# A change to a kernel

A Trainium2 kernel in Tile. Each change is traced through the code before it is run; then its result is given, and at the end why.

## The inputs

From the reference program:

~~~python
D_MODEL = 1024
BATCH = 1
SEQ = 512
DEPTH = 2
N_MIXERS = 2
N_MLA_LAYERS = (DEPTH + 1) // 2
N_SGU_LAYERS = DEPTH // 2
MLA_HEADS = 8
QK_NOPE_DIM = 128
QK_ROPE_DIM = 64
QK_HEAD_DIM = QK_NOPE_DIM + QK_ROPE_DIM
V_HEAD_DIM = 128
Q_LORA_RANK = 256
KV_LORA_RANK = 128
ROPE_THETA = 10000.0
Q_BLOCK = 128
SGU_CHUNK = 128
SGU_WIDTH = 2 * D_MODEL
SGU_GROUPS = 8
SGU_GROUP_DIM = SGU_WIDTH // SGU_GROUPS
FFN_HIDDEN = 4 * D_MODEL
NORM_EPS = 1e-6
LN_EPS = 1e-5
kernel_name = "hybrid_mla_chunked_sgu_trunk"
_first_inputs = setup_inputs
_narrow_inputs = setup_inputs
~~~

The reference program's inputs, by name, type and shape:

~~~text
x: float32 [1, 512, 1024]
positions: int32 [1, 512]
norm_mix: float32 [2, 1024]
norm_ffn: float32 [2, 1024]
final_norm: float32 [1024]
mla_w_dkv: float32 [1, 1024, 448]
mla_q_norm: float32 [1, 256]
mla_kv_norm: float32 [1, 128]
mla_w_uq: float32 [1, 256, 1536]
mla_w_ukv: float32 [1, 128, 2048]
mla_w_o: float32 [1, 1024, 1024]
sgu_w_in: float32 [1, 1024, 4096]
sgu_ln_g: float32 [1, 2048]
sgu_ln_b: float32 [1, 2048]
sgu_w_spatial: float32 [1, 8, 128, 128]
sgu_b_spatial: float32 [1, 8, 128]
sgu_w_out: float32 [1, 2048, 1024]
ffn_w_up: float32 [2, 1024, 4096]
ffn_w_down: float32 [2, 4096, 1024]
~~~

## The kernel

This version passes the check below. Parts that the changes do not touch are left out, as marked.

~~~python
import math
from contextlib import ExitStack, contextmanager
from fractions import Fraction
import concourse.bass as bass
import concourse.tile as tile
from concourse import mybir
from concourse._compat import with_exitstack
from concourse.masks import make_identity
F32 = mybir.dt.float32
F32R = mybir.dt.float32r
I32 = mybir.dt.int32
AF = mybir.ActivationFunctionType
ALU = mybir.AluOpType
PSUM = bass.MemoryType.PSUM
P = 128
T = 512
NT = T // P
D = 1024
KD = D // P
NH = 8
RQ = 256
RKV = 128
SGW = 2048
EPS = 1e-6
# ... lines 25 to 32 left out
VECS = (
    ("norm_mix", 16), ("norm_ffn", 16), ("mla_q_norm", 2), ("mla_kv_norm", 1),
    ("sgu_ln_g", 16), ("sgu_ln_b", 16),
)
def _two_pi_pieces():
    x = 2 * Fraction("3.14159265358979323846264338327950288419716939937510582097494459")
    out = []
    for _ in range(5):
        q = Fraction(2) ** (math.floor(math.log2(float(x))) - 11)
        c = (x // q) * q
        out.append(float(c))
        x -= c
    return out
@with_exitstack
def trunk(ctx: ExitStack, tc: tile.TileContext, a):
    nc = tc.nc
# ... lines 49 to 55 stand in the diff
    def nm(s):
        count[0] += 1
# ... lines 58 to 65 stand in the diff
        kw = {} if bufs is None else {"bufs": bufs}
# ... lines 67 to 77 stand in the diff
        nc.scalar.copy(hl[0], src)
        low(eng or nc.vector, hl[1], src, hl[0])
        return hl
    edge = [None, None]
    def split_scaled(hl, src, g, square=None):
        h, l = hl
        edge[0] = nc.scalar.activation(h, src, AF.Copy, scale=g)
        if square is not None:
            nc.scalar.activation(square, src, AF.Square)
        edge[1] = nc.vector.scalar_tensor_tensor(
            out=l, in0=src, scalar=g, in1=h.bitcast(F32), op0=ALU.mult, op1=ALU.subtract
        )
        return hl
    @contextmanager
    def behind(ins):
        with tc.issue_after(ins[0].ins), tc.issue_after(ins[1].ins):
            yield
# ... lines 95 to 101 stand in the diff
        return w[r0 : r0 + rows, c0 : c0 + cols].rearrange("(k p) c -> p k c", p=P)
    @contextmanager
    def in_order():
        traced = nc.cur_bb.bb.instructions
        first = traced[-1] if len(traced) else None
        yield
        traced = list(nc.cur_bb.bb.instructions)
        at = 0 if first is None else next(
            k for k in reversed(range(len(traced))) if traced[k] is first
        ) + 1
        before = {}
# ... lines 113 to 128 left out
    ident = pers.tile([P, P], F32, name="ident")
    make_identity(nc, ident)
    ones = pers.tile([P, P], F32, name="ones")
    nc.vector.memset(ones, 1.0)
    ones_r = pers.tile([P, P], F32R, name="ones_r")
    nc.scalar.copy(ones_r, ones)
    mhalf = pers.tile([P, NT], F32, name="mhalf")
# ... lines 136 to 142 stand in the diff
    aab = pers.tile([P, NT, 32], F32, name="aab")
    G = pers.tile([P, nrow], F32, name="G")
    def gcol(key, k):
        return G[:, off[key] + k : off[key] + k + 1]
    def tok_sums(sq):
        st = psum()
        for i in range(NT):
            nc.tensor.matmul(
                st[:, i : i + 1], lhsT=sq[:, i * P : (i + 1) * P], rhs=ones[:, 0:1],
                start=True, stop=True,
            )
        return st[:, 0:NT]
    def inv_sqrt(v):
        r = small()
        nc.gpsimd.tensor_tensor(out=r, in0=v, in1=mhalf, op=ALU.pow)
        return r
    def diagonals(r):
        dg = tmp((P, NT, P))
        nc.vector.tensor_tensor(
            out=dg, in0=ident.unsqueeze(1).broadcast_to([P, NT, P]),
            in1=r.unsqueeze(2).broadcast_to([P, NT, P]), op=ALU.mult,
        )
        return dg.rearrange("p i q -> p (i q)")
    def row_form(dg, parts=False):
        ps = psum()
        if not parts:
            nc.tensor.matmul(ps, lhsT=ones, rhs=dg, start=True, stop=True)
        else:
# ... lines 171 to 208 stand in the diff
    gx = [None] * KD
    dkv = [None, None]
    cuts = (0, 1, 2, 4, 6, 8)
# ... lines 212 to 217 stand in the diff
    mask = latents.tile([P, T], F32, name="mask")
    with tc.tile_pool(name="start", bufs=1) as stp:
        rows = stp.tile([nrow, P], F32, name="rows")
        nc.sync.dma_start(rows, a["vecs"])
# ... lines 222 to 233 stand in the diff
            if c == 0:
                nc.sync.dma_start(posi, a["positions"].rearrange("b (i p) -> (b i) p", p=P))
                nc.sync.dma_start(invf, a["inv_freq"].partition_broadcast(P))
        posf = stp.tile([NT, P], F32, name="posf")
        def angles():
            def stile(s):
                return stp.tile([P, NT, 32], F32, tag="ang", name=nm(s), bufs=6)
            nc.gpsimd.tensor_tensor(
                out=ang, in0=pos.unsqueeze(2).broadcast_to([P, NT, 32]),
                in1=invf.unsqueeze(1).broadcast_to([P, NT, 32]), op=ALU.mult,
# ... lines 244 to 246 left out
            def rounded(q, step):
                k = stile("k")
                if step == 1.0:
                    ts(out=k, in0=q, scalar1=MAGIC, scalar2=None, op0=ALU.add)
                    ts(out=k, in0=k, scalar1=MAGIC, scalar2=None, op0=ALU.subtract)
                else:
                    ts(out=k, in0=q, scalar1=1.0 / step, scalar2=MAGIC, op0=ALU.mult, op1=ALU.add)
                    ts(out=k, in0=k, scalar1=MAGIC, scalar2=step, op0=ALU.subtract, op1=ALU.mult)
                return k
            q = stile("q")
            ts(out=q, in0=ang, scalar1=0.5 / math.pi, scalar2=None, op0=ALU.mult)
# ... lines 258 to 262 left out
            yield
            parts = []
# ... lines 265 to 267 left out
            ):
                part = stp.tile([P, NT, 32], F32, tag="part", name=nm("part"), bufs=13)
                nc.scalar.activation(part, k, AF.Copy, scale=C[c])
                parts.append(part)
            yield
            for part in parts:
                nc.gpsimd.tensor_sub(ang, ang, part)
            yield
            ts = nc.vector.tensor_scalar
            ts(out=q, in0=ang, scalar1=0.5 / math.pi, scalar2=None, op0=ALU.mult)
            yield
            k = stile("k")
            ts(out=k, in0=q, scalar1=MAGIC, scalar2=None, op0=ALU.add)
            yield
            ts(out=k, in0=k, scalar1=MAGIC, scalar2=None, op0=ALU.subtract)
            for c in range(3):
                yield
                nc.vector.scalar_tensor_tensor(
                    out=ang, in0=k, scalar=-C[c], in1=ang, op0=ALU.mult, op1=ALU.add
                )
            yield
            ts(out=ang, in0=ang, scalar1=3.1415925, scalar2=-3.1415925, op0=ALU.min, op1=ALU.max)
            yield
            nc.vector.scalar_tensor_tensor(
                out=aab, in0=ang, scalar=-1.0, in1=ang, op0=ALU.mult, op1=ALU.max
            )
# ... lines 294 to 310 stand in the diff
                dkv[b] = wtiles(4, 448)
            h, l = dkv[b]
            s = slice(k0, k0 + cuts[c + 1] - cuts[c])
            split((h[:, s, :], l[:, s, :]), draw[c])
        def dkv_mm(m, k, terms=None):
            if lat[m] is None:
                lat[m] = psum()
            h, l = dkv[k // 4]
            cs = slice(col[m], col[m] + P)
            mm3(
                lat[m], (h[:, k % 4, cs], l[:, k % 4, cs]), gx[k], k == 0, k == KD - 1,
                terms or (0, 1, 2),
            )
        sums = stp.tile([P, NC, NT], F32, name="sums")
        def x_squares(c):
            n = cuts[c + 1] - cuts[c]
# ... lines 327 to 333 stand in the diff
            for m in range(4):
                dkv_mm(m, k, terms)
        warm = psum()
        for _ in range(WARM):
            nc.tensor.transpose(warm[:, 0:P], ident, ident)
        gps = psum()
        nc.tensor.transpose(gps[:, 0:nrow], rows, ident[0:nrow, 0:nrow])
        pos = stp.tile([P, NT], F32, name="pos")
        with in_order():
# ... lines 343 to 350 left out
            pps = psum()
            nc.tensor.transpose(pps[:, 0:NT], posf, ident[0:NT, 0:NT])
# ... lines 353 to 358 left out
            turn = angles()
            next(turn)
            mms(0, (1, 2))
            x_tr(2)
            x_tr(3)
# ... lines 364 to 379 stand in the diff
                x_squares(c)
            mms(2)
            x_tr(6)
            x_tr(7)
# ... lines 384 to 391 stand in the diff
            m = small()
            nc.vector.tensor_reduce(
                out=m, in_=sums.rearrange("p c i -> p i c"), axis=mybir.AxisListType.X, op=ALU.add
            )
            nc.vector.tensor_scalar(
                out=m, in0=m, scalar1=1.0 / D, scalar2=EPS, op0=ALU.mult, op1=ALU.add
            )
            nc.gpsimd.tensor_tensor(out=rx, in0=m, in1=mhalf, op=ALU.pow)
            for _ in turn:
                pass
    with tc.tile_pool(name="att", bufs=1) as att:
# ... lines 403 to 409 stand in the diff
        def chained(sq, n, scale):
            st = tok_sums(sq)
            m = small()
            nc.vector.tensor_tensor(out=m, in0=st, in1=rx2, op=ALU.mult)
            nc.vector.tensor_scalar(
                out=m, in0=m, scalar1=1.0 / n, scalar2=EPS, op0=ALU.mult, op1=ALU.add
            )
            r = inv_sqrt(m)
            def rest():
                r2 = small()
                nc.vector.scalar_tensor_tensor(
                    out=r2, in0=r, scalar=scale, in1=rx, op0=ALU.mult, op1=ALU.mult
                )
                return r2
            return rest
        def rope(eng, src, n, cs, sn, dst, new=tmp):
            s4 = src.rearrange("p n (e f) -> p n e f", e=2)
            A, B = new((P, n, 2, 32)), new((P, n, 2, 32))
            eng.tensor_tensor(
                out=A, in0=s4, in1=cs.unsqueeze(2).broadcast_to([P, n, 2, 32]), op=ALU.mult
            )
            eng.tensor_tensor(
                out=B, in0=s4, in1=sn.unsqueeze(2).broadcast_to([P, n, 2, 32]), op=ALU.mult
            )
            eng.tensor_sub(dst[:, :, 0:32], A[:, :, 0, :], B[:, :, 1, :])
            eng.tensor_add(dst[:, :, 32:64], A[:, :, 1, :], B[:, :, 0, :])
        def stack():
            return att.tile([P, 4, 2, 64], F32R, tag="pt", name=nm("st"), bufs=10)
        qps = [None] * NT
        def q_rope_mm(i):
            qps[i] = psum()
            isl = slice(i * P, (i + 1) * P)
            for k in range(2):
                mm3(
                    qps[i], (cq[k][0][:, isl], cq[k][1][:, isl]),
# ... lines 445 to 449 left out
        def q_rope(i):
            if i < 2:
                eng, qs = nc.vector, qps[i].rearrange("p (h c) -> p h c", h=NH)
            else:
                eng, qs = nc.gpsimd, space[:, 0].rearrange("p (h c) -> p h c", h=NH)
# ... lines 455 to 465 left out
        def q_stack(i):
            qst[i] = []
            for hh in range(2):
                st = stack()
# ... lines 470 to 474 left out
        def q_rope_tr(i, hh):
# ... lines 476 to 481 left out
            for h4 in range(4):
                dst = qr[hh * 4 + h4][:, i * P : (i + 1) * P]
                src = ps[:, h4 * P : (h4 + 1) * P]
# ... lines 485 to 489 left out
        def query(h):
            ps = psum()
            cs = slice(h * P, (h + 1) * P)
# ... lines 493 to 499 left out
        def value_products(h, i2):
            ps = psum()
            for j in range(2):
                isl = slice((i2 * 2 + j) * P, (i2 * 2 + j + 1) * P)
# ... lines 504 to 507 left out
            return lambda: V.__setitem__((h // 2, i2), split(pair(gxp, "g"), ps))
# ... lines 509 to 512 left out
        def k_tile(shape=(P, NT, 64)):
            return att.tile(list(shape), F32, tag="kr", name=nm("kr"), bufs=4)
        def k_rope_tr():
            for v in range(2):
                ps = psum()
                for i in range(NT):
                    nc.tensor.transpose(
                        ps[:, i * P : (i + 1) * P],
                        krs[v][:, i].rearrange("p e f -> p (e f)").bitcast(F32), ident,
                    )
                t = att.tile([P, T], F32R, name=f"krT{v}")
                nc.scalar.copy(t, ps)
                krT2.append(t)
        with in_order():
            for k in range(4, KD):
                dkv_mm(2, k)
            sq_kv = tmp()
            nc.scalar.activation(sq_kv, lat[2], AF.Square)
            for k in range(4, KD):
                dkv_mm(0, k)
            sq_q = tmp()
            split_scaled(cq[0], lat[0], gcol("mla_q_norm", 0), sq_q)
            qrw = uq_part(128, 192)
            nc.scalar.activation(sin, ang, AF.Sin)
            nc.scalar.activation(cos, aab, AF.Sin, scale=-1.0, bias=halfpi)
            rx2 = small()
            nc.vector.tensor_mul(rx2, rx, rx)
            rkv = chained(sq_kv, RKV, 1.0)()
            dg = diagonals(rkv)
            for k in range(4, KD):
                dkv_mm(1, k)
            sq = tmp()
            split_scaled(cq[1], lat[1], gcol("mla_q_norm", 1), sq)
            nc.gpsimd.tensor_add(sq_q, sq_q, sq)
            qnw = uq_part(0, 128)
            for k in range(4, KD):
                dkv_mm(3, k)
# ... lines 550 to 567 stand in the diff
            kv_part(0, 2)
            q_rope_mm(0)
            q_rope(0)
            nrq = nrq_rest()
            rq = small()
            nc.gpsimd.tensor_scalar(
                out=rq, in0=nrq, scalar1=-1.0, scalar2=None, op0=ALU.mult
            )
            kps = psum()
            for i in range(NT):
                nc.tensor.transpose(kps[:, i * P : (i + 1) * P], krT[:, i * P : (i + 1) * P], ident)
# ... lines 579 to 581 left out
            nc.vector.tensor_tensor(
                out=kr, in0=kps.rearrange("p (i c) -> p i c", c=P)[:, :, 64:128],
                in1=rx.unsqueeze(2).broadcast_to([P, NT, 64]), op=ALU.mult,
# ... lines 585 to 589 left out
            krs = [stack() for _ in range(2)]
            for e in range(2):
                nc.scalar.copy(krs[0][:, :, e, :], kro)
            q_rope(1)
            for e in range(2):
                low(nc.vector, krs[1][:, :, e, :], kro, krs[0][:, :, 0, :])
# ... lines 596 to 612 left out
        def scores(h):
            sums, rs = small(), small()
# ... lines 615 to 621 left out
            for i in range(NT):
                n = (i + 1) * P
                isl = slice(i * P, (i + 1) * P)
# ... lines 625 to 633 left out
                nc.vector.tensor_tensor_reduce(
                    out=sm[:, 0:n], in0=s, in1=mask[:, T - n : T], scale=-1.0, scalar=-NEG,
                    op0=ALU.add, op1=ALU.min, accum_out=mx,
                )
                nc.gpsimd.tensor_mul(mx, mx, rq[:, i : i + 1])
                p = att.tile([P, n], F32, tag=f"p{i}", name=nm("p"), bufs=1)
                marks[0] = nc.scalar.activation(
                    p, sm[:, 0:n], AF.Exp, scale=nrq[:, i : i + 1], bias=mx,
                    accum_out=sums[:, i : i + 1],
# ... lines 643 to 650 left out
        def probs_tr(h):
            ps = [psum() for _ in range(3)]
            for i in range(NT):
                for j in range(i + 1):
                    b, c = place[j]
                    c += (i - j) * P
                    nc.tensor.transpose(
                        ps[b][:, c : c + P], pr[h, i][:, j * P : (j + 1) * P], ident
                    )
            out = []
            for b, w in ((0, 512), (1, 512), (2, 256)):
                hl = tuple(t[:, 0:w] for t in pair(att, "pt", 10))
                out.append(split(hl, ps[b][:, 0:w]))
            pt[h] = out
        O = {}
        def attend(h):
            ps = psum()
            for j in range(NT):
                vs = slice((j % 2) * 256 + (h % 2) * P, (j % 2) * 256 + (h % 2 + 1) * P)
                vv = V[h // 2, j // 2]
                b, c = place[j]
                ww = slice(c, c + (NT - j) * P)
                mm3(
                    ps[:, j * P : T], (vv[0][:, vs], vv[1][:, vs]),
                    (pt[h][b][0][:, ww], pt[h][b][1][:, ww]), j == 0, j == NT - 1,
                )
# ... lines 677 to 706 stand in the diff
                waiting.pop(0)()
        splits = []
        def sgo(n):
            for _ in range(min(n, len(splits))):
                splits.pop(0)()
# ... lines 712 to 715 left out
        with behind(marks):
# ... lines 717 to 720 left out
        with behind(marks):
            kv_part(4, NH)
        for h in range(NH):
            if h in (3, 5):
                parts, pieces = project(0, (h - 3) // 2, cut=2)
                splits += parts
                waiting += pieces
            probs_tr(h)
            first, second = (keys, query) if h in (1, 3) else (query, keys)
            if 1 <= h and h + 2 < NH:
                first(h + 2)
            if h + 1 < NH:
                scores(h + 1)
            if h + 2 < NH:
# ... lines 735 to 739 left out
            if h % 2 == 0 and h + 2 < NH:
                values(h + 2)
            pgo(h)
        go(8)
        for u in range(2):
# ... lines 745 to 819 stand in the diff
        v = sg.tile([P, NT, SGW], F32, name="v")
        st = sg.tile([P, NT, 4, 6], F32, name="st")
        mv = sg.tile([P, NT, 2], F32, name="mv")
        def staged(i):
            return v[:, 2 * i : 2 * i + 2, SGW - 512 :].rearrange("p a (b t) -> p a b t", t=P)
# ... lines 825 to 838 left out
        def mix_transposed(gg):
            ps = psum()
            for g4 in range(4):
                nc.tensor.transpose(ps[:, g4 * P : (g4 + 1) * P], wsp[:, gg, g4, :], ident)
            nc.scalar.copy(wt_half(gg), ps)
        def mix_shifts(gg):
            ps = psum()
            nc.tensor.matmul(ps, lhsT=ones, rhs=wt_half(gg), start=True, stop=True)
            for g4 in range(4):
                for e in range(2):
                    j = 2 * (gg * 4 + g4) + e
                    nc.vector.scalar_tensor_tensor(
                        out=Bt[:, j, :], in0=ps[:, g4 * P : (g4 + 1) * P],
                        scalar=gcol("sgu_ln_b", j), in1=bsp[:, gg, g4, :],
                        op0=ALU.mult, op1=ALU.add,
                    )
        for c in range(4):
            acc = [psum() for _ in range(NT)]
            for kk in range(2):
                wh, wl = unit(wview(w_in, kk * 512, 512, SGW + c * 512, 512), 4, 512)
                for i in range(NT):
                    isl = slice(i * P, (i + 1) * P)
                    for k4 in range(4):
                        k = kk * 4 + k4
                        mm3(
                            acc[i], (gx[k][0][:, isl], gx[k][1][:, isl]),
# ... lines 865 to 871 stand in the diff
                if kk == 0 and c == 2:
                    mix_shifts(0)
                    mix_shifts(1)
            for i in range(NT):
                vc = v[:, i, c * 512 : (c + 1) * 512]
                nc.scalar.activation(vc, acc[i], AF.Gelu, scale=r[:, i : i + 1])
                nc.vector.bn_stats(out=st[:, i, c, :], in_=vc)
            if c == 0:
                rb = row_form(dg, True)
        wu = None
        uu = {}
        def u_tile(j):
            nonlocal wu
            if j % 2 == 0:
                wu = unit(wview(w_in, 0, D, j * P, 256), KD, 256)
            ps = psum()
            cs = slice((j % 2) * P, (j % 2 + 1) * P)
            for k in range(KD):
                mm3(ps, (wu[0][:, k, cs], wu[1][:, k, cs]), gx[k], k == 0, k == KD - 1)
            t = tmp()
            nc.vector.tensor_tensor(out=t, in0=ps, in1=rb, op=ALU.mult)
            nc.scalar.activation(t, t, AF.Gelu)
            uu[j] = t
        def mixed_tile(j):
            ps = psum()
# ... lines 897 to 901 left out
            m = tmp((P, NT, P))
            nc.vector.scalar_tensor_tensor(
                out=m, in0=ps.rearrange("p (i t) -> p i t", t=P), scalar=gcol("sgu_ln_g", j),
                in1=Bt[:, j : j + 1, :].broadcast_to([P, NT, P]), op0=ALU.mult, op1=ALU.add,
            )
            m = m.rearrange("p i t -> p (i t)")
            nc.vector.tensor_mul(m, m, uu.pop(j))
# ... lines 909 to 924 stand in the diff
        var = small()
        nc.vector.tensor_scalar(out=var, in0=mv[:, :, 1], scalar1=LN_EPS, scalar2=None, op0=ALU.add)
        rstd = inv_sqrt(var)
        for i in range(NT):
            nc.vector.tensor_scalar(
                out=v[:, i, :], in0=v[:, i, :], scalar1=mv[:, i, 0:1], scalar2=rstd[:, i : i + 1],
                op0=ALU.subtract, op1=ALU.mult,
            )
        u_tile(1)
        waiting = []
        hid = []
        def go(n):
            for _ in range(min(n, len(waiting))):
                waiting.pop(0)()
        for j in range(16):
            go(2)
            hid.append(mixed_tile(j))
            go(2)
            if j + 2 < 16:
                u_tile(j + 2)
            if j % 2:
                assert not waiting
# ... lines 947 to 997 stand in the diff
                )
            def mean(i, e, rest):
                m = small(1)
                nc.vector.tensor_scalar(
                    out=m, in0=ssum[:, i, e : e + 1], scalar1=1.0 / D, scalar2=rest,
                    op0=ALU.mult, op1=ALU.add,
                )
                return m
            def inverse(m):
                r = small(1)
                nc.gpsimd.tensor_tensor(out=r, in0=m, in1=mhalf[:, 0:1], op=ALU.pow)
                return r
# ... lines 1010 to 1018 stand in the diff
                block(i, 512, 512, 1)
                finish(i)
            block(2, 0, 512, 0)
            block(2, 512, 512, 1)
            finish(2)
            i = NT - 1
            z = [tmp() for _ in range(2)]
            m = EPS
            for e, (c0, cols) in enumerate(((0, 512), (512, 256), (768, 256))):
# ... lines 1028 to 1034 stand in the diff
            nc.vector.tensor_scalar(out=z[1], in0=z[1], scalar1=r, scalar2=None, op0=ALU.mult)
# ... lines 1036 to 1042 stand in the diff
]
def kernel(**inputs):
    import numpy as np
    import concourse.bacc as bacc
    from concourse.bass_utils import run_bass_kernel_spmd
    nc = bacc.Bacc("TRN2", target_bir_lowering=False, num_devices=1)
    arrays = {n: np.ascontiguousarray(inputs[n]) for n in _INS}
    arrays["vecs"] = np.concatenate([np.asarray(inputs[n]).reshape(-1, P) for n, _ in VECS])
    arrays["inv_freq"] = (10000.0 ** (-np.arange(0, 64, 2) / 64)).astype(np.float32)
    aps = {}
    for n, v in arrays.items():
        aps[n] = nc.dram_tensor(f"in_{n}", v.shape, mybir.dt.from_np(v.dtype), kind="ExternalInput").ap()
    aps["out"] = nc.dram_tensor("out_0", (1, T, D), F32, kind="ExternalOutput").ap()
# ... lines 1056 to 1059 left out
~~~

## The check

Each version is built for the chip and then run in the instruction-level simulator with its race detector on. The run must end, and the outputs must be finite and agree with the reference within bounds. A version can fail by a data race, a semaphore race, a deadlock, NaN or inf, wrong values, a read of memory that it has not written, or a refusal by the build. The simulator fills memory that was never written with NaN and refuses most reads of bytes that still belong to an earlier tile. Tile gives a tile its slot at its first write; tiles of one tag take their slots in the order in which the code first writes them, while other ready work may be reordered; a deadlock over slots is found when the kernel is built.

## Change 1, to the kernel above

~~~diff
--- before.py
+++ after.py
@@ -49,7 +49,6 @@
     pers = ctx.enter_context(tc.tile_pool(name="pers", bufs=1))
     gxp = ctx.enter_context(tc.tile_pool(name="gxp", bufs=16))
     wp = ctx.enter_context(tc.tile_pool(name="wp", bufs=3))
-    tp = ctx.enter_context(tc.tile_pool(name="tp", bufs=7))
     sp = ctx.enter_context(tc.tile_pool(name="sp", bufs=12))
     psp = ctx.enter_context(tc.tile_pool(name="psp", bufs=8, space=PSUM))
     count = [0]
@@ -58,8 +57,20 @@
         return f"{s}_{count[0]}"
     def psum():
         return psp.tile([P, T], F32, tag="ps", name=nm("ps"))
-    def tmp(shape=(P, T)):
-        return tp.tile(list(shape), F32, tag="t", name=nm("t"))
+    scratch = []
+    raws = []
+    @contextmanager
+    def stage(n_raw, n):
+        with tc.tile_pool(name=nm("rp"), bufs=n_raw) as r, tc.tile_pool(name=nm("tp"), bufs=n) as p:
+            raws.append(r)
+            scratch.append(p)
+            yield
+            raws.pop()
+            scratch.pop()
+    def raw_tile(shape, name="wr"):
+        return raws[-1].tile(list(shape), F32, tag="wr", name=nm(name))
+    def tmp(shape=(P, T), tag="t", **kw):
+        return scratch[-1].tile(list(shape), F32, tag=tag, name=nm(tag), **kw)
     def small(n=NT):
         return sp.tile([P, n], F32, tag=f"s{n}", name=nm("s"))
     def pair(pool, tag, bufs=None, n=T):
@@ -67,11 +78,13 @@
         h = pool.tile([P, n], F32R, tag=tag, name=nm("h"), **kw)
         l = pool.tile([P, n], F32R, tag=tag, name=nm("l"), **kw)
         return h, l
-    def mm3(out, l, r, start, stop, terms=(0, 1, 2)):
+    def mm3(out, l, r, start, stop, terms=(0, 1, 2), **kw):
         (lh, ll), (rh, rl) = l, r
         for t in terms:
             lhsT, rhs = ((lh, rh), (lh, rl), (ll, rh))[t]
-            nc.tensor.matmul(out, lhsT=lhsT, rhs=rhs, start=start and t == 0, stop=stop and t == 2)
+            nc.tensor.matmul(
+                out, lhsT=lhsT, rhs=rhs, start=start and t == 0, stop=stop and t == 2, **kw
+            )
     def low(eng, l, src, h):
         return eng.tensor_sub(l, src, h.bitcast(F32))
     def split(hl, src, eng=None):
@@ -95,7 +108,7 @@
     def wtiles(n1, n2):
         return tuple(wp.tile([P, n1, n2], F32R, tag=t, name=nm(t)) for t in ("wh", "wl"))
     def unit(src, n1, n2):
-        raw = wp.tile([P, n1, n2], F32, tag="wr", name=nm("wr"), bufs=2)
+        raw = raw_tile((P, n1, n2), "wr")
         nc.sync.dma_start(raw, src)
         return split(wtiles(n1, n2), raw)
     def wview(w, r0, rows, c0, cols):
@@ -136,7 +149,7 @@
     nc.vector.memset(mhalf, -0.5)
     halfpi = pers.tile([P, 1], F32, name="halfpi")
     nc.vector.memset(halfpi, math.pi / 2)
-    x = [pers.tile([P, T], F32, name=f"x{k}") for k in range(KD)]
+    x = pers.tile([P, NT, D], F32, name="x")
     sin = pers.tile([P, NT, 32], F32, name="sin")
     cos = pers.tile([P, NT, 32], F32, name="cos")
     ang = pers.tile([P, NT, 32], F32, name="ang")
@@ -171,38 +184,32 @@
             h, l = dg
             nc.tensor.matmul(ps, lhsT=ones_r, rhs=h, start=True, stop=False)
             nc.tensor.matmul(ps, lhsT=ones_r, rhs=l, start=False, stop=True)
-        rb = tp.tile([P, T], F32, tag="rb", name=nm("rb"), bufs=1)
+        rb = tmp(tag="rb", bufs=1)
         nc.scalar.copy(rb, ps)
         return rb
     class Norm:
         def __init__(self):
-            self.acc = None
-        def add(self, k):
-            if self.acc is None:
-                self.acc = tp.tile([P, T], F32, tag="acc", name=nm("acc"), bufs=1)
-                nc.scalar.activation(self.acc, x[k], AF.Square)
-            else:
-                sq = tmp()
-                nc.scalar.activation(sq, x[k], AF.Square)
-                eng = nc.vector if k == KD - 1 else nc.gpsimd
-                eng.tensor_add(self.acc, self.acc, sq)
-        def rows(self, new):
-            h, l = split(new(), self.acc)
-            st = psum()
-            for i in range(NT):
-                isl = slice(i * P, (i + 1) * P)
-                for x_, start in ((h, True), (l, False)):
-                    nc.tensor.matmul(
-                        st[:, 2 * i : 2 * i + 2], lhsT=x_[:, isl], rhs=ones_r[:, 0:2],
-                        start=start, stop=not start,
-                    )
+            self.sums = sp.tile([P, NT, 2], F32, tag="ss", name=nm("ss"), bufs=2)
+        def add(self, i, u):
+            sq = tmp()
+            nc.scalar.activation(
+                sq, x[:, i, u * 512 : (u + 1) * 512], AF.Square,
+                accum_out=self.sums[:, i, u : u + 1],
+            )
+        def mean(self):
             m = small()
+            nc.vector.tensor_tensor(
+                out=m, in0=self.sums[:, :, 0], in1=self.sums[:, :, 1], op=ALU.add
+            )
             nc.vector.tensor_scalar(
-                out=m, in0=st[:, 0 : 2 * NT].rearrange("p (i e) -> p i e", e=2)[:, :, 0],
-                scalar1=1.0 / D, scalar2=EPS, op0=ALU.mult, op1=ALU.add,
-            )
-            r = inv_sqrt(m)
-            return r, split(new(), diagonals(r))
+                out=m, in0=m, scalar1=1.0 / D, scalar2=EPS, op0=ALU.mult, op1=ALU.add
+            )
+            return m
+    def features(k, g):
+        ps = psum()
+        for i in range(NT):
+            nc.tensor.transpose(ps[:, i * P : (i + 1) * P], x[:, i, k * P : (k + 1) * P], ident)
+        return split_scaled(pair(gxp, "g"), ps, g)
     wd = a["mla_w_dkv"][0]
     col = (0, 128, 256, 320)
     lat = [None] * 4
@@ -212,6 +219,7 @@
     NC = len(cuts) - 1
     rx = small()
     lp = ctx.enter_context(ExitStack())
+    lp.enter_context(stage(2, 7))
     latents = lp.enter_context(tc.tile_pool(name="latents", bufs=1))
     cq = [pair(latents, "c", 6) for _ in range(2)]
     ckv = pair(latents, "c", 6)
@@ -222,12 +230,11 @@
         posi = stp.tile([NT, P], I32, name="posi")
         invf = stp.tile([P, 32], F32, name="invf")
         xsrc = a["x"].rearrange("b (i p) d -> p (b i) d", p=P)
-        xin, draw = [], []
+        draw = []
         for c in range(NC):
             n = cuts[c + 1] - cuts[c]
-            t = stp.tile([P, NT, n * P], F32, name=f"xin{c}")
-            nc.sync.dma_start(t, xsrc[:, :, cuts[c] * P : cuts[c + 1] * P])
-            xin.append(t)
+            cs = slice(cuts[c] * P, cuts[c + 1] * P)
+            nc.sync.dma_start(x[:, :, cs], xsrc[:, :, cs])
             t = stp.tile([P, n, 448], F32, name=f"draw{c}")
             nc.sync.dma_start(t, wview(wd, cuts[c] * P, n * P, 0, 448))
             draw.append(t)
@@ -294,17 +301,14 @@
             yield
         xps = {}
         def x_tr(k):
-            c = max(c for c in range(NC) if cuts[c] <= k)
             xps[k] = psum()
             for i in range(NT):
                 nc.tensor.transpose(
                     xps[k][:, i * P : (i + 1) * P],
-                    xin[c][:, i, (k - cuts[c]) * P : (k - cuts[c] + 1) * P], ident,
+                    x[:, i, k * P : (k + 1) * P], ident,
                 )
         def x_split(k):
-            gx[k] = split_scaled(pair(gxp, "g"), xps[k], gcol("norm_mix", k))
-        def x_copy(k):
-            nc.scalar.copy(x[k], xps.pop(k))
+            gx[k] = split_scaled(pair(gxp, "g"), xps.pop(k), gcol("norm_mix", k))
         def dkv_split(c):
             b, k0 = cuts[c] // 4, cuts[c] % 4
             if k0 == 0:
@@ -327,7 +331,8 @@
             for i in range(NT):
                 junk = stp.tile([P, n * P], F32, tag=f"sq{n}", name=nm("sq"), bufs=2)
                 nc.vector.tensor_tensor_reduce(
-                    out=junk, in0=xin[c][:, i, :], in1=xin[c][:, i, :], scale=1.0, scalar=0.0,
+                    out=junk, in0=x[:, i, cuts[c] * P : cuts[c + 1] * P],
+                    in1=x[:, i, cuts[c] * P : cuts[c + 1] * P], scale=1.0, scalar=0.0,
                     op0=ALU.mult, op1=ALU.add, accum_out=sums[:, c, i : i + 1],
                 )
         def mms(k, terms=None):
@@ -364,16 +369,12 @@
             x_split(2)
             dkv_split(2)
             x_split(3)
-            x_copy(0)
-            x_copy(1)
             mms(1)
             x_tr(4)
             x_tr(5)
             x_split(4)
             dkv_split(3)
             x_split(5)
-            x_copy(2)
-            x_copy(3)
             next(turn)
             next(turn)
             for c in range(3):
@@ -384,8 +385,6 @@
             x_split(6)
             dkv_split(4)
             x_split(7)
-            for k in range(4, 8):
-                x_copy(k)
             mms(3)
             x_squares(3)
             x_squares(4)
@@ -403,7 +402,7 @@
         wuq = a["mla_w_uq"][0].rearrange("(k p) (h c) -> p k h c", p=P, h=NH)
         def uq_part(c0, c1):
             n = c1 - c0
-            raw = wp.tile([P, 2, NH, n], F32, tag="wr", name=nm("wq"), bufs=2)
+            raw = raw_tile((P, 2, NH, n), "wq")
             for k in range(2):
                 nc.sync.dma_start(raw[:, k], wuq[:, k, :, c0:c1])
             return split(wtiles(2, NH * n), raw.rearrange("p k h c -> p k (h c)"))
@@ -550,18 +549,18 @@
             rkv_b = row_form(dg)
             krT = tmp()
             nc.scalar.copy(krT, lat[3])
-            cn = tp.tile([P, T], F32, tag="acc", name="cn", bufs=1)
+            cn = tmp(tag="acc", bufs=1)
             nc.vector.scalar_tensor_tensor(
                 out=cn, in0=lat[2], scalar=gcol("mla_kv_norm", 0), in1=rkv_b,
                 op0=ALU.mult, op1=ALU.mult,
             )
             split(ckv, cn)
-            kvr = wp.tile([P, NH, 256], F32, tag="wr", name="kvr", bufs=2)
+            kvr = raw_tile((P, NH, 256), "kvr")
             nc.sync.dma_start(kvr, a["mla_w_ukv"][0].rearrange("p (h c) -> p h c", h=NH))
             kvw = wtiles(NH, 256)
             def kv_part(h0, h1):
                 split(tuple(t[:, h0:h1, :] for t in kvw), kvr[:, h0:h1, :])
-            space = wp.tile([P, 4, T], F32, tag="wr", name="space", bufs=2)
+            space = raw_tile((P, 4, T), "space")
             q_rope_mm(2)
             nrq_rest = chained(sq_q, RQ, -SCALE)
             q_rope(2)
@@ -677,30 +676,29 @@
             O[h] = split(pair(att, "qo", 13), ps)
         wo = a["mla_w_o"][0]
         def project(h0, u, after=None, cut=1):
-            raw = wp.tile([P, 4, 512], F32, tag="wr", name=nm("wr"), bufs=2)
+            raw = raw_tile((P, 4, 512), "wr")
             nc.sync.dma_start(raw, wview(wo, h0 * P, 512, u * 512, 512))
             wh, wl = wtiles(4, 512)
             def part(k):
                 with behind(marks):
                     split((wh[:, k : k + cut, :], wl[:, k : k + cut, :]), raw[:, k : k + cut, :])
-            def piece(d4):
-                d = u * 4 + d4
+            us = slice(u * 512, (u + 1) * 512)
+            def piece(i):
                 ps = psum()
-                cs = slice(d4 * P, (d4 + 1) * P)
+                isl = slice(i * P, (i + 1) * P)
                 for k in range(4):
-                    mm3(ps, (wh[:, k, cs], wl[:, k, cs]), O[h0 + k], k == 0, k == 3)
-                nc.vector.tensor_add(x[d], x[d], ps)
+                    oh, ol = O[h0 + k]
+                    mm3(ps, (oh[:, isl], ol[:, isl]), (wh[:, k, :], wl[:, k, :]), k == 0, k == 3)
+                nc.vector.tensor_add(x[:, i, us], x[:, i, us], ps)
                 if after is not None:
-                    after(d)
+                    after(i, u)
             return (
                 [lambda k=k: part(k) for k in range(0, 4, cut)],
-                [lambda d4=d4: piece(d4) for d4 in range(4)],
-            )
-        next_gx = [None] * KD
+                [lambda i=i: piece(i) for i in range(NT)],
+            )
         norm = Norm()
-        def after(d):
-            next_gx[d] = split_scaled(pair(gxp, "g"), x[d], gcol("norm_ffn", d))
-            norm.add(d)
+        def after(i, u):
+            norm.add(i, u)
         waiting = []
         def go(n):
             for _ in range(min(n, len(waiting))):
@@ -745,75 +743,122 @@
             parts, pieces = project(4, u, after, 4)
             for f in parts + pieces:
                 f()
+        gx0 = [features(k, gcol("norm_ffn", k)) for k in range(KD)]
     lp.close()
-    def ffn(layer, gx, norm, pool, nbuf, after, meanwhile=None, last=None):
+    def ffn(layer, gx, norm, pool, after=None, last=None):
         w_up, w_dn = a["ffn_w_up"][layer], a["ffn_w_down"][layer]
-        rb = None
-        waiting = []
-        hid = []
-        def square(ps):
-            t = tmp()
+        m = norm.mean()
+        r2 = small()
+        nc.vector.reciprocal(r2, m)
+        H = T // 2
+        def quarter():
+            return tuple(pool.tile([P, 4, H], F32R, tag="q", name=nm("q"), bufs=10) for _ in range(2))
+        def accumulate(i, u, ps):
+            xs = x[:, i, u * 512 : (u + 1) * 512]
             nc.vector.scalar_tensor_tensor(
-                out=t, in0=ps, scalar=0.0, in1=rb, op0=ALU.max, op1=ALU.mult
-            )
-            s = tmp()
-            nc.scalar.activation(s, t, AF.Square)
-            h, l = pair(pool, "hid", nbuf)
-            nc.scalar.activation(h, t, AF.Square)
-            low(nc.vector, l, s, h)
-            hid.append((h, l))
+                out=xs, in0=ps, scalar=r2[:, i : i + 1], in1=xs, op0=ALU.mult, op1=ALU.add
+            )
+        def raw_weights(src):
+            raw = raw_tile((P, 4, 512), "wr")
+            nc.sync.dma_start(raw, src)
+            return raw
+        def product(acc, l, r, first):
+            for b in range(2):
+                bs = slice(b * P, (b + 1) * P)
+                for k in range(4):
+                    mm3(
+                        acc[b], (l[0][:, k, bs], l[1][:, k, bs]), (r[0][:, k, :], r[1][:, k, :]),
+                        first and k == 0, k == 3, skip_group_check=True,
+                    )
         for c in range(4):
-            hid.clear()
+            s = pool.tile([P, 8, T], F32, tag="s", name=nm("s"))
+            a11, a12 = s[:, 0:4, 0:H], s[:, 4:8, 0:H]
+            a21, a22 = s[:, 0:4, H:T], s[:, 4:8, H:T]
             for u in range(4):
-                src = wview(w_up, 0, D, c * 1024 + u * 256, 256)
-                if c == 0 and u == 1:
-                    with behind(edge):
-                        wh, wl = unit(src, KD, 256)
-                else:
-                    wh, wl = unit(src, KD, 256)
+                wh, wl = unit(wview(w_up, 0, D, c * 1024 + u * 256, 256), KD, 256)
                 for f in range(2):
                     ps = psum()
                     cs = slice(f * P, (f + 1) * P)
                     for k in range(KD):
                         mm3(ps, (wh[:, k, cs], wl[:, k, cs]), gx[k], k == 0, k == KD - 1)
-                    waiting.append(ps)
-                    if c == u == 0:
-                        if f == 1:
-                            r, dg = norm.rows(lambda: pair(pool, "hid", nbuf))
-                        continue
-                    if rb is None:
-                        rb = row_form(dg, True)
-                    for ps in waiting:
-                        square(ps)
-                    waiting.clear()
-                if c == 3 and meanwhile is not None:
-                    meanwhile(u)
+                    t = tmp()
+                    nc.scalar.activation(t, ps, AF.Relu)
+                    nc.scalar.activation(s[:, u * 2 + f, :], t, AF.Square)
+                if u == 1:
+                    A11 = split(quarter(), a11)
+            A12 = split(quarter(), a12)
             if c == 3 and last is not None:
-                last(hid)
+                last(r2, accumulate, raw_weights, (A11, A12, split(quarter(), a21), split(quarter(), a22)))
                 break
-            for u in range(4):
-                wh, wl = unit(wview(w_dn, c * 1024, 1024, u * 256, 256), 8, 256)
-                for f in range(2):
-                    d = u * 2 + f
-                    ps = psum()
-                    cs = slice(f * P, (f + 1) * P)
-                    for k in range(8):
-                        mm3(ps, (wh[:, k, cs], wl[:, k, cs]), hid[k], k == 0, k == 7)
-                    nc.vector.tensor_add(x[d], x[d], ps)
-                    if c == 3:
-                        after(d)
-    gx0 = next_gx
-    next_gx1 = [None] * KD
+            def wq(kh, u):
+                return raw_weights(wview(w_dn, c * 1024 + kh * 512, 512, u * 512, 512))
+            sub = nc.vector.tensor_sub
+            b11, b21 = wq(0, 0), wq(1, 0)
+            A22 = split(quarter(), a22)
+            nc.vector.tensor_add(a22, a21, a22)
+            nc.vector.tensor_sub(a21, a11, a21)
+            nc.vector.tensor_sub(a11, a22, a11)
+            S2 = split(quarter(), a11)
+            X, Y = [psum() for _ in range(2)], [psum() for _ in range(2)]
+            B = split(wtiles(4, 512), b11)
+            product(X, A11, B, True)
+            for b in range(2):
+                accumulate(b, 0, X[b])
+            B = split(wtiles(4, 512), b21)
+            b12, b22 = wq(0, 1), wq(1, 1)
+            Z = [psum() for _ in range(2)]
+            product(Z, A12, B, True)
+            for b in range(2):
+                accumulate(b, 0, Z[b])
+                if c == 3:
+                    after(b, 0)
+            sub(b11, b12, b11)
+            t2 = raw_tile((P, 4, 512), "wr")
+            sub(t2, b22, b11)
+            B = split(wtiles(4, 512), t2)
+            product(X, S2, B, False)
+            for b in range(2):
+                accumulate(b, 1, X[b])
+            sub(b21, b21, t2)
+            sub(b12, b22, b12)
+            S3 = split(quarter(), a21)
+            B = split(wtiles(4, 512), b12)
+            product(X, S3, B, False)
+            for b in range(2):
+                accumulate(2 + b, 1, X[b])
+            B = split(wtiles(4, 512), b21)
+            product(X, A22, B, False)
+            for b in range(2):
+                accumulate(2 + b, 0, X[b])
+                if c == 3:
+                    after(2 + b, 0)
+            sub(a12, a12, a11)
+            S1 = split(quarter(), a22)
+            B = split(wtiles(4, 512), b11)
+            product(Y, S1, B, True)
+            for b in range(2):
+                accumulate(2 + b, 1, Y[b])
+                if c == 3:
+                    after(2 + b, 1)
+            S4 = split(quarter(), a12)
+            B = split(wtiles(4, 512), b22)
+            product(Y, S4, B, False)
+            for b in range(2):
+                accumulate(b, 1, Y[b])
+                if c == 3:
+                    after(b, 1)
     norm1 = Norm()
-    def after_mlp0(d):
-        next_gx1[d] = split_scaled(pair(gxp, "g"), x[d], gcol("norm_mix", KD + d))
-        norm1.add(d)
-    with tc.tile_pool(name="ffn0", bufs=1) as fp:
-        ffn(0, gx0, norm, fp, 30, after_mlp0)
-    gx = next_gx1
-    next_gx2 = [None] * KD
+    def after_mlp0(i, u):
+        norm1.add(i, u)
+        if (i, u) == (3, 0):
+            gx1.extend(features(k, gcol("norm_mix", KD + k)) for k in range(4))
+    gx1 = []
+    with stage(5, 3), tc.tile_pool(name="ffn0", bufs=1) as fp:
+        ffn(0, gx0, norm, fp, after_mlp0)
+        gx1.extend(features(k, gcol("norm_mix", KD + k)) for k in range(4, KD))
+    gx = gx1
     norm2 = Norm()
-    with tc.tile_pool(name="sgu", bufs=1) as sg:
+    with stage(2, 7), tc.tile_pool(name="sgu", bufs=1) as sg:
         w_in, w_out = a["sgu_w_in"][0], a["sgu_w_out"][0]
         wt = sg.tile([P, 8, P], F32, name="wt")
         Bt = sg.tile([P, 16, P], F32, name="Bt")
@@ -865,7 +910,8 @@
                             (wh[:, k4, :], wl[:, k4, :]), k == 0, k == KD - 1,
                         )
                 if kk == 0 and c == 0:
-                    r, dg = norm1.rows(lambda: pair(sg, "hid", 8))
+                    r = inv_sqrt(norm1.mean())
+                    dg = split(pair(sg, "hid", 8), diagonals(r))
                 if kk == 0 and c == 1:
                     mix_transposed(0)
                     mix_transposed(1)
@@ -909,16 +955,19 @@
             return split(pair(sg, "hid", 8), m)
         def gate_pieces(c, hid):
             wh, wl = unit(wview(w_out, c * 256, 256, 0, D), 2, D)
-            def piece(d):
+            def piece(u, i):
                 ps = psum()
-                cs = slice(d * P, (d + 1) * P)
+                us = slice(u * 512, (u + 1) * 512)
+                isl = slice(i * P, (i + 1) * P)
                 for k in range(2):
-                    mm3(ps, (wh[:, k, cs], wl[:, k, cs]), hid[k], k == 0, k == 1)
-                nc.vector.tensor_add(x[d], x[d], ps)
+                    mm3(
+                        ps, (hid[k][0][:, isl], hid[k][1][:, isl]), (wh[:, k, us], wl[:, k, us]),
+                        k == 0, k == 1,
+                    )
+                nc.vector.tensor_add(x[:, i, us], x[:, i, us], ps)
                 if c == 7:
-                    next_gx2[d] = split_scaled(pair(gxp, "g"), x[d], gcol("norm_ffn", KD + d))
-                    norm2.add(d)
-            return [lambda d=d: piece(d) for d in range(KD)]
+                    norm2.add(i, u)
+            return [lambda u=u, i=i: piece(u, i) for u in range(2) for i in range(NT)]
         u_tile(0)
         for i in range(NT):
             nc.vector.bn_aggr(out=mv[:, i, :], in_=st[:, i])
@@ -947,51 +996,39 @@
                 waiting = gate_pieces(j // 2, hid)
                 hid = []
         go(8)
-    with tc.tile_pool(name="ffn1", bufs=1) as fp:
+        gx2 = [features(k, gcol("norm_ffn", KD + k)) for k in range(KD)]
+    with stage(5, 3), tc.tile_pool(name="ffn1", bufs=1) as fp:
         gb = fp.tile([P, D], F32, name="gb")
         nc.sync.dma_start(gb, a["final_norm"].partition_broadcast(P))
-        y = fp.tile([P, NT, D], F32, name="y")
         out = a["out"].rearrange("b (i p) d -> p (b i) d", p=P)
-        def x_tokens(u):
-            for d in (2 * u, 2 * u + 1):
-                ps = psum()
-                for i in range(NT):
-                    nc.tensor.transpose(
-                        ps[:, i * P : (i + 1) * P], x[d][:, i * P : (i + 1) * P], ident
-                    )
-                dst = y[:, :, d * P : (d + 1) * P]
-                src = ps.rearrange("p (i c) -> p i c", c=P)
-                if d % 2 == 0:
-                    nc.scalar.copy(dst, src)
-                else:
-                    nc.vector.tensor_copy(dst, src)
-        def last_products(hid):
+        def last_products(r2, accumulate, raw_weights, quarters):
             w_dn = a["ffn_w_down"][1]
             ws = {}
-            for uo in range(2):
-                for kk in range(2):
-                    src = wview(w_dn, 3 * 1024 + kk * 512, 512, uo * 512, 512)
-                    if uo + kk < 2:
-                        wh, wl = unit(src, 4, 512)
-                        parts = [(wh[:, k4, :], wl[:, k4, :]) for k4 in range(4)]
+            for u in range(2):
+                for kh in range(2):
+                    raw = raw_weights(wview(w_dn, 3 * 1024 + kh * 512, 512, u * 512, 512))
+                    if u + kh < 2:
+                        wh, wl = split(wtiles(4, 512), raw)
+                        parts = [(wh[:, k, :], wl[:, k, :]) for k in range(4)]
                     else:
-                        raw = wp.tile([P, 4, 512], F32, tag="wr", name=nm("wr"), bufs=2)
-                        nc.sync.dma_start(raw, src)
-                        parts = [split(pair(gxp, "g"), raw[:, k4, :]) for k4 in range(4)]
-                    for k4 in range(4):
-                        ws[uo, kk * 4 + k4] = parts[k4]
+                        parts = [split(pair(gxp, "g"), raw[:, k, :]) for k in range(4)]
+                    for k in range(4):
+                        ws[u, kh * 4 + k] = parts[k]
             ssum = fp.tile([P, NT, 3], F32, name="ssum")
             def block(i, c0, cols, e):
                 ps = psum()[:, 0:cols]
-                isl = slice(i * P, (i + 1) * P)
-                uo, w0 = c0 // 512, c0 % 512
+                bs = slice(i % 2 * P, (i % 2 + 1) * P)
+                u, w0 = c0 // 512, c0 % 512
                 for k in range(8):
+                    h, l = quarters[i // 2 * 2 + k // 4]
                     mm3(
-                        ps, (hid[k][0][:, isl], hid[k][1][:, isl]),
-                        tuple(t[:, w0 : w0 + cols] for t in ws[uo, k]), k == 0, k == 7,
+                        ps, (h[:, k % 4, bs], l[:, k % 4, bs]),
+                        tuple(t[:, w0 : w0 + cols] for t in ws[u, k]), k == 0, k == 7,
                     )
-                yy = y[:, i, c0 : c0 + cols]
-                nc.vector.tensor_add(yy, yy, ps)
+                yy = x[:, i, c0 : c0 + cols]
+                nc.vector.scalar_tensor_tensor(
+                    out=yy, in0=ps, scalar=r2[:, i : i + 1], in1=yy, op0=ALU.mult, op1=ALU.add
+                )
                 junk = tmp()
                 nc.scalar.activation(
                     junk[:, 0:cols], yy, AF.Square, accum_out=ssum[:, i, e : e + 1]
@@ -1010,9 +1047,9 @@
             def finish(i):
                 r = inverse(mean(i, 1, mean(i, 0, EPS)))
                 nc.vector.scalar_tensor_tensor(
-                    out=y[:, i, :], in0=y[:, i, :], scalar=r, in1=gb, op0=ALU.mult, op1=ALU.mult,
-                )
-                nc.sync.dma_start(out[:, i, :], y[:, i, :])
+                    out=x[:, i, :], in0=x[:, i, :], scalar=r, in1=gb, op0=ALU.mult, op1=ALU.mult,
+                )
+                nc.sync.dma_start(out[:, i, :], x[:, i, :])
             for i in range(0, 2):
                 block(i, 0, 512, 0)
             for i in range(0, 2):
@@ -1028,7 +1065,7 @@
                 block(i, c0, cols, e)
                 m = mean(i, e, m)
                 nc.vector.tensor_mul(
-                    z[c0 // 512][:, c0 % 512 : c0 % 512 + cols], y[:, i, c0 : c0 + cols],
+                    z[c0 // 512][:, c0 % 512 : c0 % 512 + cols], x[:, i, c0 : c0 + cols],
                     gb[:, c0 : c0 + cols],
                 )
             r = inverse(m)
@@ -1036,7 +1073,7 @@
             nc.scalar.activation(z[0], z[0], AF.Copy, scale=r)
             for uo in (1, 0):
                 nc.sync.dma_start(out[:, i, uo * 512 : (uo + 1) * 512], z[uo])
-        ffn(1, next_gx2, norm2, fp, 20, None, x_tokens, last_products)
+        ffn(1, gx2, norm2, fp, None, last_products)
 _INS = [
     "x", "positions", "final_norm", "mla_w_dkv", "mla_w_uq", "mla_w_ukv", "mla_w_o", "sgu_w_in",
     "sgu_w_spatial", "sgu_b_spatial", "sgu_w_out", "ffn_w_up", "ffn_w_down",
~~~

### Trace

1. The diff in order.
   - Pools: `tp` and the `wr` tag of `wp` go; `stage(n_raw, n)` opens both on demand, and `raw_tile`/`tmp` use the top of two lists.
   - `mm3`: passes `**kw` to matmul.
   - `x`: eight feature-major tiles become one token-major `[P, NT, D]`, 16 KiB as before.
   - `Norm`: per-token sums through `accum_out`, tag `ss`, bufs 2; `features(k, g)` transposes x into PSUM and splits into `gxp`.
   - Start: DMAs write `x[:, :, cs]`; `x_copy` goes; `x_split` pops.
   - `project`: tokens become the output partitions.
   - `ffn`: rewritten with quarters, tags `q` and `s`, and seven products per chunk.
   - SGU: `gate_pieces` is token-major; its norm uses `norm1.mean()`.
   - ffn1: `y` becomes `x`, and `last_products` takes quarters.

2. Is any `tmp()` or `raw_tile()` called with an empty list? `lp.enter_context(stage(2, 7))` precedes `latents`; lines between the helpers and it only define functions or call `small()`. After `lp.close()` the calls lie in `with stage(5, 3)` or `with stage(2, 7)`. `Norm()` outside them uses `sp`, and `features` uses `psp` and `gxp`. The printed calls all find a pool, and the pools close in reverse order.

3. Who writes x before its first read? For c = 0, `nc.sync.dma_start(x[:, :, cs], ...)` fills columns 0..127, and `x_tr(0)` reads just those; for c = 4, columns 768..1023 serve k = 6, 7. `x_squares` reads the same slices. All 1024 columns are written, and the residual needs no further copy. The printed `x_copy` calls, k = 0 to 7, are all deleted, so `xps.pop(k)` in `x_split` is the one remaining consumer.

4. Space in the ffn1 stage, in bytes, with small tiles taken as 32.
   - `pers`: seven 512-byte tiles 3584, x 16384, mhalf and halfpi 64, G (67 columns) 288: 20320.
   - `gxp`: 16 × 2048 = 32768. `wp`: 6 × 8192 = 49152. `sp`: 12 × 32 twice, plus 64: 832. Base 103072.
   - Stage: 5 × 8192 + 3 × 2048 = 47104.
   - `ffn1`: q 10 × 4096 = 40960, s 16384, gb 4096, ssum 64: 61504.
   - Total 211680. The Trainium skill's SBUF page gives 224 KiB less 16 KiB of descriptor scratch, about 208 KiB. That leaves about 1,200 bytes on the printed tiles. Lines 113 to 128 are left out and could hold small tiles, so this is tight but fits as printed. The other stages match the former sizes within 64 bytes.

5. Do the seven products give the right block matrix? `a22 = a21 + a22` is S1; `tensor_sub(a21, a11, a21)` is A11 − A21 = S3; `a11 = a22 - a11` is S2; later `a12 - a11` is S4. A11, A12 and A22 are split before these overwrites, and A11 at `u == 1`, when blocks 0..3 of s are complete.
   - Weights: b11 becomes T1 = B12 − B11, t2 = B22 − T1, b21 becomes B21 − T2, b12 becomes T3 = B22 − B12. t2 is formed before b12 changes, and the split of B11 precedes the change of b11.
   - Top left: A11·B11, then A12·B21. Top right: X = P1 + P6, then Y = P5 + P3. Bottom right: X = P1 + P6 + P7, then Y = P5. Bottom left: X = P1 + P6 + P7 + A22·(B21 − T2). These are the Winograd identities, sign included.

6. Does continued accumulation in X survive an intermediate stop? `product(X, A11, B, True)` sets start on the first matmul of each bank; later calls pass False. Per the Trainium skill's PSUM page, a matmul without `first_mm` adds where the bit is set, `last_mm` has no effect, and a synchronised mid-group read is allowed. X[0], X[1], Y and Z are separate full-bank tiles, so no start in another clears their bits. Y's second use likewise adds P3. DVE reads between groups are ordered against PE by tile tracking.

7. Can slots lock up?
   - `wr`, 5: b11, b21, b12, b22 and t2 are exactly five live; t2's write needs only a former up-projection raw to be free, and all four have been split by then. The next chunk's raws follow in write order.
   - `q`, 10: A11, A12, A22, S2, S3 take 10; S1 takes the pair of A11, last read by the first product, already ahead in program order. S4 takes A12's.
   - `s`, 1: the next chunk's Square waits for the S1 and S4 splits, which do not depend on it.
   - PSUM, 8: X, Z and Y make six; at (3, 0) X has had its last read, so four `features` tiles rotate through.
   - `t`, 3: at the end z[0], z[1] and one junk.
   - `gxp`: gx1 takes gx0's slots after c = 3's last up-projection. None waits on a later writer.

8. Does `after_mlp0` read finished columns? In c = 3 the u = 0 finals come as (0,0), (1,0), (2,0), (3,0); the features for k < 4 read columns 0..511 after the last of them. For u = 1, each `after` follows the Y accumulation, and k = 4..7 comes after ffn returns. Every (i, u) slot of `sums` is written once before `mean`.

9. Is the norm scale right? The old code formed (relu(ps)·r)²; now relu(ps)² is multiplied by `r2 = 1/m` with m including EPS, on token partitions through `scalar=r2[:, i : i + 1]`. r² equals 1/m, and the scale commutes with the down product per token. Block tokens b and 2 + b match H = 256.

10. `last_products`: `quarters[i // 2 * 2 + k // 4]` gives i = 0 → 0, 1; i = 3 → 2, 3, in the order (A11, A12, A21, A22), split untouched since the break precedes the in-place sums. Three `wtiles` pairs plus four gxp pairs hold the weights. x already carries chunks 0..2, so `ps * r2 + x` completes it. `after` is None but used only at c == 3, past the break.

11. Operands: each new `scalar_tensor_tensor` has one PSUM input; no GpSimd instruction gains a PSUM operand; `inv_sqrt` takes an SBUF tile; matmuls are 128×128 by 128×512, one bank. `project` and `gate_pieces` swap operands consistently, each giving token rows and 512 columns.

12. The forecast is a pass. The riskiest new access is the re-accumulation into X after DVE has read it; start is set only in the first `product` on those banks, and every `product` passes `skip_group_check=True`. What remains is the margin of about 1,200 bytes and the numerical loss from the seven-product form.

Verdict before the run: it passes the check (chance of passing: 82 in 100).

### Result

The version passed the check.

## Why change 1 passed

A near version deadlocked:

~~~text
DeadlockException: Deadlock detected!
Tile wr_585_2459 (needed by I-2460, InstTensorTensor from kernel.py::817) is waiting for a slot of tag 'wr' of pool 'rp_530' (bufs=4); all of that tag's slots are held by wr_567_2373, wr_568_2375, wr_581_2426, wr_582_2428.
If the tiles on a line above must be live at the same time, raise bufs= for their tag or give some of them another tag.
  line 1093, in kernel: with tile.TileContext(nc) as tc:
~~~

From that version to this one:

~~~diff
--- before.py
+++ after.py
@@ -854,5 +854,5 @@
             gx1.extend(features(k, gcol("norm_mix", KD + k)) for k in range(4))
     gx1 = []
-    with stage(4, 4), tc.tile_pool(name="ffn0", bufs=1) as fp:
+    with stage(5, 3), tc.tile_pool(name="ffn0", bufs=1) as fp:
         ffn(0, gx0, norm, fp, after_mlp0)
         gx1.extend(features(k, gcol("norm_mix", KD + k)) for k in range(4, KD))
@@ -998,5 +998,5 @@
         go(8)
         gx2 = [features(k, gcol("norm_ffn", KD + k)) for k in range(KD)]
-    with stage(4, 4), tc.tile_pool(name="ffn1", bufs=1) as fp:
+    with stage(5, 3), tc.tile_pool(name="ffn1", bufs=1) as fp:
         gb = fp.tile([P, D], F32, name="gb")
         nc.sync.dma_start(gb, a["final_norm"].partition_broadcast(P))
~~~

The tightest place is the raw-weight pool in the down projection. `sub(t2, b22, b11)` writes a fifth `wr` tile while four others must stay live. All four are still read after it: `b21` in `sub(b21, b21, t2)`, `b12` and `b22` in `sub(b12, b22, b12)`, `b11` in the split for the S1 product, and `b22` again in the split for the S4 product. `with stage(5, 3)` gives the tag its fifth slot. By then the four up-projection raws have been split, so their slots come free in turn.

The near version had `stage(4, 4)`. Its message says that `wr_585_2459`, needed by an InstTensorTensor, waits for a slot of `wr` (bufs=4), all held by `wr_567_2373`, `wr_568_2375`, `wr_581_2426` and `wr_582_2428`. The message does not give the Python names; likely they are `t2` and `b11`, `b21`, `b12`, `b22`. The write cannot start until a holder is released, and every holder has a read behind that write.

The rule comes from the message and the code: a tag needs as many slots as tiles that must be live together. The same change stands on ffn1's stage, whose chunks 0 to 2 run the same code; that stage alone with four slots was not run.

On a chip. No chip run of this version is shown, and a pass in the simulator leaves that open.

The trace in hindsight. Step 7 decided it: "b11, b21, b12, b22 and t2 are exactly five live" is the count that the near message confirms.

Step 4, "The other stages match the former sizes within 64 bytes", is false. The start pool loses the `xin` tiles, 4 × 1024 × 4 = 16384 bytes, and the SGU stage no longer holds the 2048-byte `acc` slot. Both shrink, while ffn0 grows: its pools went from 34816 + 61440 = 96256 bytes to 47104 + 57344 = 104448, still below the ffn1 stage. Its ffn1 sum, 211680 with about 1,200 bytes spare, recounts correctly but leaves out unprinted lines.

Step 11, "matmuls are 128×128 by 128×512", is false for the last token block, where two pieces have 256 columns.

Step 2, "only define functions or call `small()`", is false as worded: the printed lines there also make `pers` tiles and run memsets and copies. None of them calls `tmp` or `raw_tile`, so its conclusion stands.

The pass settles the space doubt for the build and the numerical doubt for this check.

To carry over. When a change forms sums of staged tiles in place, count how many tiles of the tag still have a later read at the moment a new one is first written, and compare that with `bufs`.
